# A change to a kernel

A Trainium2 kernel in raw Bass. Each change is traced through the code before it is run; then its result is given, and at the end why.

## The inputs

From the reference program:

~~~python
D_MODEL = 1024
BATCH = 1
SEQ = 256
DEPTH = 1
GLA_HEADS = 4
GLA_DK = D_MODEL // 2 // GLA_HEADS
GLA_DV = D_MODEL // GLA_HEADS
GLA_QK_W = GLA_HEADS * GLA_DK
GLA_V_W = GLA_HEADS * GLA_DV
GLA_GATE_RANK = 16
GLA_GATE_NORMALIZER = 16.0
GLA_LOG_GATE_MIN = -0.5
GLA_CHUNK = 64
SWA_HEADS = 8
SWA_KV_HEADS = 2
SWA_HEAD_DIM = 128
SWA_Q_W = SWA_HEADS * SWA_HEAD_DIM
SWA_KV_W = SWA_KV_HEADS * SWA_HEAD_DIM
SWA_WINDOW = 128
SWA_BLOCK = 128
ROPE_THETA = 10000.0
D_FF = -(-8 * D_MODEL // (3 * 256)) * 256
NORM_EPS = 1e-6
IN_SPLITS = (GLA_QK_W, GLA_QK_W, GLA_V_W, GLA_V_W, GLA_GATE_RANK, GLA_GATE_RANK,
             SWA_Q_W, SWA_KV_W, SWA_KV_W, D_MODEL, D_MODEL)
D_IN = sum(IN_SPLITS)
DEPTH_2 = 2
MLA_HEADS = 4
QK_NOPE = 128
QK_ROPE = 64
V_HEAD = 128
Q_RANK = 384
KV_RANK = 256
Q_BLOCK = 128
HG_HEADS = 4
HG_KEY = 128
HG_VAL = 128
HG_CHUNK = 64
MLA_WIDTH = MLA_HEADS * V_HEAD
HG_WIDTH = HG_HEADS * HG_VAL
HG_FDIM = HG_HEADS * HG_KEY
DENSE_FF = 2816
TOP_K = 2
def setup_inputs(seed=0):
    out = dict(first_inputs(seed))
    for name, value in second_inputs(seed + 1).items():
        if name != "x":
            out[name + "_2"] = value
    return out
def setup_inputs(seed=0):
    import zlib
    import numpy as np
    out = dict(_drawn_inputs(seed))
    spreads = {}
    factors = {'gla_gate_bias_fwd': 4.422,
     'gla_gate_bias_bwd': 2.817,
     'gla_out_norm_g': 3.125,
     'swa_q_norm_g': 3.329,
     'swa_k_norm_g': 4.454,
     'swa_sinks': 8.0,
     'q_a_norm_2': 5.192,
     'kv_a_norm_2': 4.609,
     'hg_lower_bounds_2': 8.0,
     'hg_out_norm_2': 4.821,
     'ffn_norm_2': 3.601}
    for name, (base, spread) in spreads.items():
        noise = np.random.default_rng([zlib.crc32(name.encode()), seed]).standard_normal(out[name].shape)
        drawn = base * np.exp(spread * noise) if base else spread * noise
        out[name] = __import__('jax').numpy.asarray(drawn.astype(out[name].dtype))
    for name, factor in factors.items():
        out[name] = (out[name] * factor).astype(out[name].dtype)
    return out
~~~

## The kernel

This version passes the check below. Parts that the changes do not touch are left out, as marked.

~~~python
from contextlib import ExitStack
import numpy as np
import concourse.bass as bass
from concourse import mybir
from concourse.bass import IndirectOffsetOnAxis
ALU = mybir.AluOpType
ACT = mybir.ActivationFunctionType
F32 = mybir.dt.float32
F32R = mybir.dt.float32r
I32 = mybir.dt.int32
U32 = mybir.dt.uint32
AX_X = mybir.AxisListType.X
P = 128
TOKENS = 256
T = TOKENS // P
D = 1024
# ... lines 17 to 19 left out
GLA_HEADS, GLA_DK, GLA_DV, GLA_RANK = 4, 128, 256, 16
SWA_HEADS, SWA_KV, HD, WINDOW = 8, 2, 128, 128
D_FF = 2816
Q_RANK, KV_RANK, ROPE = 384, 256, 64
MLA_HEADS, NOPE, V_HEAD = 4, 128, 128
HG_HEADS = 4
EXPERTS, EXPERT_FF = 8, 3584
LEVELS = [64, 32, 16, 8, 4, 2, 1]
LN_F_FLOOR = float(np.log(1e-30))
SLOT = 2048
SUB = 1024
BUFFERS = 4
SLOTS = 7
# ... lines 33 to 38 stand in the diff
MOE_SUBS = 2 * MOE_LOADS
FF_UNIT = 256
# ... lines 41 to 47 left out
CONST_WORDS = 0
# ... lines 49 to 55 left out
    half = HD // 2
# ... lines 57 to 59 left out
    tiles = lambda a: a.reshape(T, P, -1).transpose(1, 0, 2).reshape(P, -1)
# ... lines 61 to 76 left out
    def told(name):
        counts[name] = counts.get(name, 0) + 1
        return counts[name]
# ... lines 80 to 82 left out
    def add(name, weight, start, width, k=KD):
# ... lines 84 to 138 left out
def build(nc, A, out):
# ... lines 140 to 165 left out
        down = A[f"{weight}_down"].rearrange("(k p) n -> p k n", p=P)
# ... lines 167 to 179 left out
    for j, (_, _, piece) in enumerate(subs):
# ... lines 181 to 187 left out
    USED0, HI0, LO0 = len(subs), made["w_hi_ready"], made["w_lo_by_vector"]
    load_freed = {}
    for j, (i, _, piece) in enumerate(subs):
        load_freed[i] = lo_count[j] if piece is not None else ("w_used", j + 1)
    with ExitStack() as ctx:
        sems = {}
        def sem(name):
            if name not in sems:
                sems[name] = ctx.enter_context(nc.semaphore(name))
            return sems[name]
# ... lines 198 to 206 left out
        const_sb = sb("const_sb", CONST_WORDS)
        level_masks = ctx.enter_context(nc.sbuf_tensor("level_masks", [P, (len(LEVELS) + 1) * P], I32))
        small = sb("small_sb", 304)
        more = sb("more_sb", 256 + 256)
        bank = [ctx.enter_context(nc.psum_tensor(f"bank{i}", [P, 512], F32)) for i in range(8)]
        gemm_bank, pair_bank = bank[0:4], bank[4:8]
        def work(at, words):
            assert at + words <= WORK
            at += DENSE_SLOTS * SLOT + SCRATCH
            return arena[:, at:at + words]
# ... lines 217 to 221 left out
        def piece_of(view, piece):
            axis, start, size = piece
# ... lines 224 to 226 left out
        def raw(j):
            i, _, piece = subs[j]
# ... lines 229 to 241 left out
        def tiles(ap, t=T):
            return ap.rearrange("p (t n) -> p t n", t=t)
        def over(ap, position, size):
            ap = ap.unsqueeze(position)
            shape = list(ap.shape)
            shape[position] = size
            return ap.to_broadcast(shape)
        le, ge, gt, lt, ident, ones = (const(c) for c in ("le", "ge", "gt", "lt", "ident", "ones"))
# ... lines 250 to 252 left out
        log_lb, log_rest = const_sb[:, lb_at:lb_at + 512], const_sb[:, lb_at + 512:lb_at + 1024]
        iota, inv_freq = const("iota"), const("inv_freq")
# ... lines 255 to 260 stand in the diff
        head_ms, head_rinv = tiny(20), tiny(20)
        row_max, sink_exp, row_sum, row_rec = tiny(16), tiny(16), tiny(16), tiny(16)
        sinks = tiny(SWA_HEADS)
        position = tiny(T).bitcast(I32)
# ... lines 265 to 317 left out
        mix, n_o = h, tiles(n_bT)
        n_c_junk = scratch(4096 + 512, 1024)
# ... lines 320 to 339 stand in the diff
        expert_parts = [("gate", 0), ("up", 0)]
        for s in range(1, MOE_STEPS):
            expert_parts += [("gate", s), ("up", s), ("down", s - 1)]
        expert_parts.append(("down", MOE_STEPS - 1))
# ... lines 344 to 364 left out
        def _(sp):
            for half in range(2):
                cols = slice(half * 512, (half + 1) * 512)
                sp.dma_start(x[:, :, cols], A["x"].rearrange("a (t p) d -> p (a t) d", p=P)[:, :, cols]) \
                    .then_inc(sem(f"x_landed{half}"), 16)
            for i, (src, k, width) in enumerate(loads):
                if i >= DENSE_SLOTS:
                    sp.wait_ge(sem(load_freed[i - DENSE_SLOTS][0]), load_freed[i - DENSE_SLOTS][1])
                sp.dma_start(slot(slot_of[i], k, width), src).then_inc(sem(f"landed{slot_of[i]}"), 16)
            def load(e, i):
                sp.dma_start(slot(i % SLOTS, *expert_shape(i)), expert_source(i, e)) \
                    .then_inc(sem(f"expert_landed{i % SLOTS}"), 16)
            def freed(it, i):
                sp.wait_ge(sem("w_lo_by_vector"), it * MOE_SUBS + (LO0 + 2 * i + 2))
# ... lines 379 to 403 stand in the diff
                    sp.wait_ge(sem(load_freed[last][0]), load_freed[last][1])
# ... lines 405 to 411 stand in the diff
                with sp.Fori(1, rounds) as r:
                    for i in range(SLOTS):
# ... lines 414 to 420 stand in the diff
                    .then_inc(sem("stored"), 16)
            sp.wait_ge(sem("stored"), 16 * T)
        @block.gpsimd
        def _(pool):
            def column(dst, vec):
                pool.dma_start(dst, vec.rearrange("(k p) -> p k", p=P)).then_inc(sem("small_landed"), 16)
            def rows(dst, src, name="small_landed"):
                pool.dma_start(dst, src).then_inc(sem(name), 16)
# ... lines 429 to 446 left out
            for j, (_, _, piece) in enumerate(subs):
                if piece is not None and lo_count[j][0] == "w_lo_by_gpsimd":
# ... lines 449 to 451 left out
                    pool.tensor_tensor(buffer(w_lo_sb, j, k, n), w, buffer(w_hi_sb, j, k, n).bitcast(F32),
                                       ALU.subtract).then_inc(sem("w_lo_by_gpsimd"), 1)
            pool.wait_ge(sem("expert_gain_landed"), 16)
# ... lines 455 to 474 stand in the diff
            def three_passes(out, still, moving, start, stop):
                pe.matmul(out, still[0], moving[0], start=start, stop=False)
                pe.matmul(out, still[0], moving[1], start=False, stop=False)
                return pe.matmul(out, still[1], moving[0], start=False, stop=stop)
            def gemm(name, left=None, between={}):
                first, end = span[name]
# ... lines 481 to 495 left out
                    mm.then_inc(sem("w_used"), 1)
# ... lines 497 to 499 left out
            def whole_gemm(name, left):
                i = subs[span[name][0]][0]
                _, k_tiles, width = loads[i]
# ... lines 503 to 510 left out
                mm.then_inc(sem("w_used"), 1)
# ... lines 512 to 516 left out
            def transpose_all(name, source, k_tiles, first=0, ready={}, banks=None):
                for i in banks or range(-(-k_tiles // 2)):
# ... lines 519 to 521 left out
                    for k in range(2 * i, min(2 * i + 2, k_tiles)):
                        for t in range(T):
                            at = (k % 2) * TOKENS + t * P
                            tr = pe.transpose(b[:, at:at + P], source(k, t), ident)
# ... lines 526 to 528 left out
            def transpose_heads(name, a):
                for t in range(T):
                    b = pair(name, t)
                    for i in range(4):
                        tr = pe.transpose(b[:, i * P:(i + 1) * P], a[:, t, i * P:(i + 1) * P], ident)
# ... lines 534 to 661 left out
                def down(u, last):
                    pe.wait_ge(sem(f"{tag}_hid"), u + 1)
                    hid = [tiles(a[u % 2]) for a in (hid_hi, hid_lo)]
                    first = span[f"{tag}_down{u}"][0]
                    for i in range(2):
                        pe.wait_ge(sem(lo_count[first + i][0]), lo_count[first + i][1])
                        w = [buffer(a, first + i, 1, D) for a in (w_hi_sb, w_lo_sb)]
                        for half in range(2):
                            for t in range(T):
                                mm = three_passes(sum_bank(tag, half, t)[:, :],
                                                  [a[:, i, t * P:(t + 1) * P] for a in hid],
                                                  [a[:, 0, half * 512:(half + 1) * 512] for a in w],
                                                  u == 0 and i == 0, last and i == 1)
                            if last and i == 1 and half == 0:
                                mm.then_inc(sem("half_done"), 1)
                        mm.then_inc(sem("w_used"), 1)
# ... lines 678 to 691 left out
                            mm.then_inc(sem("w_used"), 1)
# ... lines 693 to 830 left out
            for t in range(T):
                tr = pe.transpose(b[:, t * EXPERTS:(t + 1) * EXPERTS], e_logitT[:, t * P:(t + 1) * P],
# ... lines 833 to 842 left out
            y_bank, misc = pair_bank[0:2], pair_bank[2:4]
            def take_rows(number):
                pe.wait_ge(sem("e_rows_landed"), number * 16)
                for i in range(2):
                    for k in range(4 * i, 4 * i + 4):
                        tr = pe.transpose(gemm_bank[2 + i][:, (k % 4) * CAP:(k % 4 + 1) * CAP],
                                          e_rows[:, k * P:(k + 1) * P], ident[0:CAP, 0:CAP])
                    tr.then_inc(sem("e_gathered"), 1)
            def gather():
                pe.wait_ge(sem("e_placed"), T)
                for i in range(2):
                    for k in range(4 * i, 4 * i + 4):
                        for t in range(T):
# ... lines 856 to 862 stand in the diff
                def into_hidden(kind, s):
                    b = gemm_bank[2 * (s % 2) + (kind == "up")]
                    for i in range(4):
                        w = piece(part_end[kind, s] - 4 + i)
# ... lines 867 to 869 left out
                        mm.then_inc(sem("w_used"), 1)
                def turn(s):
                    pe.wait_ge(sem("e_hid_ready"), it * MOE_STEPS + s + 1)
                    for i in range(4):
# ... lines 874 to 885 stand in the diff
                            mm = three_passes(y_bank[half][0:CAP, :], [a[:, i, :] for a in hid],
                                              [a[:, 0, half * 512:(half + 1) * 512] for a in w],
                                              s == 0 and i == 0, last)
                            if last and half == 0:
                                mm.then_inc(sem("e_y0_done"), 1)
                        mm.then_inc(sem("w_used"), 1)
# ... lines 892 to 894 left out
                for s in range(MOE_STEPS - 1):
# ... lines 896 to 921 stand in the diff
            def link(instruction):
                instruction.then_inc(sem("scalar_step"), 1)
                act.wait_ge(sem("scalar_step"), told("scalar_step"))
            act.dma_start(ident, A["const_table"][:, 0:P]).then_inc(sem("first_landed"), 16)
# ... lines 926 to 928 left out
            def squares(quarters, ready, name):
                for q in quarters:
                    half, t = divmod(q, T)
                    act.wait_ge(sem(ready[q][0]), ready[q][1])
                    cols = slice(half * 512, (half + 1) * 512)
# ... lines 934 to 942 stand in the diff
                squares(range(T), quarters, f"ss_{tag}")
                act.activation(root, ones[:, 0:T], ACT.Sqrt)
                split_to(span[gemms[1]][1] + BUFFERS)
# ... lines 946 to 951 left out
            def expert_split(it, pieces):
                for j in pieces:
                    i = j // 2
                    if j % 2 == 0:
                        act.wait_ge(sem(f"expert_landed{i % SLOTS}"),
                                    it * (16 * MOE_LOADS // SLOTS) + 16 * (i // SLOTS + 1))
                    act.wait_ge(sem("w_used"), it * MOE_SUBS + (USED0 + j - BUFFERS + 1))
                    act.activation(expert_buffer(w_hi_sb, j), expert_piece(j % MOE_SUBS), ACT.Copy) \
                        .then_inc(sem("w_hi_ready"), 1)
            def gathered_hi(number):
                for i in range(2):
                    act.wait_ge(sem("e_gathered"), number * 2 + i + 1)
                    act.activation(e_hi[:, 4 * i:4 * i + 4, :], tiles(gemm_bank[2 + i][:, 0:4 * CAP], 4), ACT.Copy) \
                        .then_inc(sem("e_hi_ready"), 1)
# ... lines 966 to 973 left out
                            act.wait_ge(sem("w_used"), j - BUFFERS + 1)
                        act.activation(buffer(w_hi_sb, j, *w.shape[1:]), w, ACT.Copy).then_inc(sem("w_hi_ready"), 1)
                    split[0] = j + 1
            def evacuate(name, parts):
                split_to(span[name][1] + BUFFERS)
                act.wait_ge(sem("w_used"), span[name][1])
                for t in range(T):
                    j = gemm_at[name] + t
                    todo = parts(t)
                    for n, (dst, lo, hi, func, scale) in enumerate(todo):
                        ins = act.activation(dst, gemm_bank[j % 4][:, lo:hi], func, scale=scale)
# ... lines 985 to 1053 left out
            def ffn(tag):
                for u in range(FFN_UNITS):
                    gate_end = span[f"{tag}_gate{u}"][1]
                    split_to(gate_end + BUFFERS)
                    act.wait_ge(sem("f_scaled"), FFN_UNITS * (tag == "f2") + u + 1)
                    if u >= 2:
# ... lines 1060 to 1065 stand in the diff
                .then_inc(sem("bounds_landed"), 16)
# ... lines 1067 to 1079 stand in the diff
            act.activation(rope_cos[:, :, 0:32], rope_cos[:, :, 0:32], ACT.Sin).then_inc(sem("sines"), 1)
            act.wait_ge(sem("sines"), told("sines"))
            for l in range(2):
# ... lines 1083 to 1117 left out
                def level_exp(n):
                    half = LEVELS[n - 1]
                    E = n_E[n % 2].rearrange("p (n s c) -> p n s c", s=2, c=half)
                    X = n_X[n % 2].rearrange("p (n s c) -> p n s c", s=2, c=half)
# ... lines 1122 to 1169 left out
            act.activation(root, ones[:, 0:T], ACT.Exp)
            for t in range(T):
                act.activation(h[:, t, :], x[:, t, :], ACT.Identity, scale=rinv[:, t:t + 1]).then_inc(sem("e_scaled"), 1)
# ... lines 1173 to 1179 stand in the diff
                    finished(("gate", s))
                    act.activation(e_silu[s % 2], gemm_bank[2 * (s % 2)][0:CAP, :], ACT.Silu) \
                        .then_inc(sem("e_silu_ready"), 1)
                def hidden_hi(s):
                    act.wait_ge(sem("e_hid_turned"), it * MOE_STEPS + s + 1)
                    act.activation(hid_hi[s % 2], misc_bank[s % 2][:, 0:4 * CAP], ACT.Copy) \
                        .then_inc(sem("e_hid_hi"), 1)
                at = BUFFERS
                for s in range(MOE_STEPS):
# ... lines 1189 to 1240 stand in the diff
            def link(instruction):
                instruction.then_inc(sem("vector_step"), 1)
                dve.wait_ge(sem("vector_step"), told("vector_step"))
# ... lines 1244 to 1248 left out
            def copy_out(name, i, dst, rows=P, width=512):
                dve.tensor_copy(dst, bank_of(name, i)[0:rows, 0:width]).then_inc(sem("pair_read"), 1)
                dve.wait_ge(sem("pair_read"), told("pair_read"))
            def mul(dst, one, two, name="vector_step"):
                dve.tensor_tensor(dst, one, two, ALU.mult).then_inc(sem(name), 1)
                dve.wait_ge(sem(name), told(name))
            def mean(dst, src, count, name):
                dve.tensor_scalar(dst, src, 1.0 / count, EPS, ALU.mult, ALU.add).then_inc(sem(name), 1)
                dve.wait_ge(sem(name), told(name))
# ... lines 1258 to 1263 left out
            def split_out(name, gain=None, banks=range(KD // 2), pieces=0):
                for i in banks:
# ... lines 1266 to 1271 left out
                    else:
                        mul(hi, b, over(gain[:, k], 2, TOKENS))
                        for n in range(2):
                            ins = dve.scalar_tensor_tensor(lo[:, n, :], b[:, n, :], gain[:, 2 * i + n:2 * i + n + 1],
# ... lines 1276 to 1280 left out
            def expert_lo(it, pieces):
                for j in pieces:
                    dve.wait_ge(sem("w_hi_ready"), it * MOE_SUBS + (HI0 + j + 1))
                    dve.tensor_tensor(expert_buffer(w_lo_sb, j), expert_piece(j % MOE_SUBS),
                                      expert_buffer(w_hi_sb, j).bitcast(F32), ALU.subtract) \
                        .then_inc(sem("w_lo_by_vector"), 1)
# ... lines 1287 to 1296 left out
            def mean_square(tag):
                if f"ss_{tag}_halves" in by_halves:
                    dve.wait_ge(sem("gemm_read"), by_halves[f"ss_{tag}_halves"])
                    dve.wait_ge(sem(f"ss_{tag}"), T)
# ... lines 1301 to 1311 stand in the diff
                split_out(f"hT_{tag}", gain_T[tag])
                mean_square(tag)
# ... lines 1314 to 1322 left out
            dve.tensor_scalar(rinv_q, rinv, GLA_DK ** -0.5, None, ALU.mult).then_inc(sem("rinv_q_ready"), 1)
# ... lines 1324 to 1451 left out
                dve.wait_ge(sem("w_used"), span[gemms[1]][1])
# ... lines 1453 to 1463 left out
                    dve.wait_ge(sem("w_used"), gate_end)
                    mul(tiles(f_gate[u % 2]), tiles(gemm_bank[2 * (u % 2)][:, :]), row, "f_scaled")
                    lo_to(min(up_end + BUFFERS, ffn_range[tag][1]))
                    dve.wait_ge(sem("w_used"), up_end)
# ... lines 1468 to 1478 left out
                        dve.wait_ge(sem("w_used"), ffn_range[tag][1])
# ... lines 1480 to 1511 left out
            for l in range(2):
# ... lines 1513 to 1651 left out
                for t in range(T):
# ... lines 1653 to 1655 left out
                    part = row_max[:, t * MLA_HEADS:(t + 1) * MLA_HEADS]
# ... lines 1657 to 1680 left out
            for t in range(T):
                ins = dve.tensor_scalar(e_logit[:, t, :], b[:, t * EXPERTS:(t + 1) * EXPERTS], rinv[:, t:t + 1], None,
# ... lines 1683 to 1694 left out
            dve.tensor_tensor(e_mask, e_oh0, e_oh1, ALU.add).then_inc(sem("e_mask_ready"), 1)
# ... lines 1696 to 1703 left out
            link(dve.scalar_tensor_tensor(e_base, over(iota[:, 0:EXPERTS], 1, T), float(MAX_ROUNDS * CAP),
                                          tiles(b[:, 0:16]), ALU.mult, ALU.add))
            dve.scalar_tensor_tensor(e_pos, e_mask, -far, tiles(b[:, 0:16]), ALU.mult, ALU.add) \
                .then_inc(sem("pair_read"), 1)
# ... lines 1708 to 1719 stand in the diff
                    link(dve.tensor_scalar(e_cntx[:, 1:2], e_cnt, float(n * CAP), None, ALU.is_gt))
# ... lines 1721 to 1738 stand in the diff
                    dve.tensor_tensor(e_hid[s % 2], e_silu[s % 2], gemm_bank[2 * (s % 2) + 1][0:CAP, :], ALU.mult) \
                        .then_inc(sem("e_hid_ready"), 1)
                def hidden_lo(s):
                    dve.wait_ge(sem("e_hid_hi"), it * MOE_STEPS + s + 1)
                    dve.tensor_tensor(hid_lo[s % 2], pair_bank[2 + s % 2][:, 0:4 * CAP], hid_hi[s % 2].bitcast(F32),
                                      ALU.subtract).then_inc(sem("e_hid_split"), 1)
                at = BUFFERS
                for s in range(MOE_STEPS):
                    if s >= 1:
                        until = part_end["gate", s] + BUFFERS + 1
                        expert_lo(it, range(at, until))
                        hidden_lo(s - 1)
                        at = until
                    until = part_end["up", s] + BUFFERS
# ... lines 1753 to 1789 stand in the diff
                dve.scalar_tensor_tensor(x[:, t, :], x[:, t, :], rinv[:, t:t + 1], fin_gain, ALU.mult, ALU.mult) \
                    .then_inc(sem("result"), 1)
_OUTS = [((1, TOKENS, D), "float32")]
def kernel(**inputs):
# ... lines 1794 to 1798 left out
    for name, value in {**inputs, "const_table": table, "level_masks": masks}.items():
        a = np.ascontiguousarray(value)
        arrays[f"in_{name}"] = a
        A[name] = nc.dram_tensor(f"in_{name}", a.shape, mybir.dt.from_np(a.dtype), kind="ExternalInput").ap()
# ... lines 1803 to 1807 left out
    for part in ("gate", "up", "down"):
# ... lines 1809 to 1816 left out
~~~

## The check

Each version is built for the chip and then run in the instruction-level simulator with its race detector on. The run must end, and the outputs must be finite and agree with the reference within bounds. A version can fail by a data race, a semaphore race, a deadlock, NaN or inf, wrong values, a read of memory that it has not written, or a refusal by the build. The simulator fills memory that was never written with NaN and refuses most reads of bytes that still belong to an earlier tile.

## Change 1, to the kernel above

~~~diff
--- before.py
+++ after.py
@@ -33,6 +33,7 @@
 DENSE_SLOTS = 4
 CAP = 128
 MAX_ROUNDS = -(-TOKENS // CAP)
+LAST = EXPERTS - 1
 FF_STEP = 512
 MOE_STEPS = EXPERT_FF // FF_STEP
 MOE_LOADS = 3 * MOE_STEPS * 2
@@ -255,6 +256,7 @@
         x, h = tiles(x_sb[:, :]), tiles(h_sb[:, :])
         left_hi, left_lo = tiles(left_hi_sb[:, :], KD), tiles(left_lo_sb[:, :], KD)
         norms = ("f0", "f1", "l0", "g0", "l1", "g1")
+        norm_number = {tag: n + 1 for n, tag in enumerate((*norms, "last"))}
         gain_T = {n: tiny(KD) for n in norms}
         c_gain = [tiny(5) for _ in range(2)]
         ss, ms, root, rinv, rinv_q = tiny(2 * T), tiny(T), tiny(T), tiny(T), tiny(T)
@@ -320,20 +322,22 @@
         e_logit, e_top, e_prob, e_mask, e_pos, e_oh0, e_oh1, e_idf = (tiles(work(16 * i, 16)) for i in range(8))
         e_idx = tiles(work(128, 16)).bitcast(U32)
         e_d, e_gate, e_cnt, e_cntx = work(144, 2), tiles(work(146, 4)), work(150, 1), work(151, 2)
-        e_rowf, e_row = tiles(work(160, 4)), work(164, 4).bitcast(I32)
+        e_rowf, e_row, e_backf, e_back_row = (tiles(work(160 + 4 * i, 4)) for i in range(4))
+        e_row, e_back_row = e_row[:, :, :].bitcast(I32), e_back_row[:, :, :].bitcast(I32)
+        e_share, e_rank, e_first = tiles(work(176, 4)), tiles(work(180, 4)), tiles(work(184, 4))
         e_rounds = work(153, 1).bitcast(I32)
         e_logitT = work(6144, TOKENS)[0:EXPERTS, :]
-        e_P = tiles(work(256, T * CAP))
-        e_base, e_pick = tiles(work(512, 16)), tiles(work(528, 16))
+        e_P, e_G = tiles(work(256, T * CAP)), tiles(work(512, T * CAP))
+        e_GT = work(768, 256)[0:CAP, :]
+        e_base, e_pick, e_number = tiles(work(192, 16)), tiles(work(208, 16)), tiles(work(224, 4))
         e_hi, e_lo = left_hi[:, :, 0:CAP], left_lo[:, :, 0:CAP]
         e_silu, e_hid = ([work(1024 * n + 512 * i, 512)[0:CAP, :] for i in range(2)] for n in (1, 2))
         e_y = work(3072, 1024)[0:CAP, :]
         e_rows = work(10240, D)[0:CAP, :]
         e_back = [h, tiles(work(8192, T * D))]
         sent = nc.dram_tensor("sent", (EXPERTS, MAX_ROUNDS, CAP, D), F32, kind="Internal").ap()
-        returned = nc.dram_tensor("returned", (EXPERTS, MAX_ROUNDS, CAP, D), F32, kind="Internal").ap()
-        sent_rows, returned_rows = (a.rearrange("e r c d -> (e r c) d") for a in (sent, returned))
-        SENT = 16 * 4
+        returned = nc.dram_tensor("returned", (LAST, CAP, D), F32, kind="Internal").ap()
+        sent_rows, returned_rows = sent.rearrange("e r c d -> (e r c) d"), returned.rearrange("e c d -> (e c) d")
         fin_gain, e_gain = work(4096, 1024), work(7168, 1024)
         block = ctx.enter_context(nc.Block())
         dma = ctx.enter_context(nc.allow_non_contiguous_dma("vectors laid over partitions, small"))
@@ -379,25 +383,38 @@
             def take_rows(it, e, r):
                 sp.wait_ge(sem("e_gathered"), it * 2)
                 sp.dma_start(e_rows, sent[e, r, :, :]).then_inc(sem("e_rows_landed"), 16)
-            def own(it, e, r, more):
+            def give_rows(e):
+                sp.wait_ge(sem("e_y_read"), e * 2 + 2)
+                sp.dma_start(returned[e - 1, :, :], e_y).then_inc(sem("rows_returned"), 16)
+            def own(it, e, r, more, give=None):
                 freed(it, 1)
                 load(e, SLOTS)
                 load(e, SLOTS + 1)
                 for i in range(SLOTS + 2, MOE_LOADS):
                     freed(it, i - SLOTS)
                     load(e, i)
+                    if give is not None and i == MOE_LOADS // 3:
+                        give()
                     if more and i == MOE_LOADS // 2:
                         sp.wait_ge(sem("e_sent"), 16 * 2 * T)
                         take_rows(it + 1, e + 1, r)
-            def one_round(r):
-                first = r * EXPERTS
-                with sp.Fori(0, EXPERTS - 1) as e:
-                    it = first + e
+            def next_first(it, e):
+                for i in range(SLOTS):
+                    freed(it, i + MOE_LOADS - SLOTS)
+                    load(e + 1, i)
+            def first_round():
+                own(0, 0, 0, True)
+                next_first(0, 0)
+                with sp.Fori(1, LAST) as e:
+                    own(e, e, 0, True, lambda: give_rows(e))
+                    next_first(e, e)
+                own(LAST, LAST, 0, False, lambda: give_rows(LAST))
+            def later_round(r):
+                with sp.Fori(0, LAST) as e:
+                    it = r * EXPERTS + e
                     own(it, e, r, True)
-                    for i in range(SLOTS):
-                        freed(it, i + MOE_LOADS - SLOTS)
-                        load(e + 1, i)
-                own(first + EXPERTS - 1, EXPERTS - 1, r, False)
+                    next_first(it, e)
+                own(r * EXPERTS + LAST, LAST, r, False)
             for i in range(SLOTS):
                 if i < DENSE_SLOTS:
                     last = max(n for n in range(len(loads)) if slot_of[n] == i)
@@ -405,7 +422,7 @@
                 else:
                     sp.wait_ge(sem("pair_read"), pair_end["mixT_1"])
                 load(0, i)
-            one_round(0)
+            first_round()
             sp.wait_ge(sem("rounds_known"), 1)
             rounds = sp.value_load(e_rounds[0:1, 0:1], min_val=1, max_val=MAX_ROUNDS)
             with sp.If(rounds > 1):
@@ -414,7 +431,7 @@
                         freed(r * EXPERTS - 1, i + MOE_LOADS - SLOTS)
                         load(0, i)
                     take_rows(r * EXPERTS, 0, r)
-                    one_round(r)
+                    later_round(r)
             for t in range(T):
                 sp.wait_ge(sem("result"), t + 1)
                 sp.dma_start(out.rearrange("a (t p) d -> p (a t) d", p=P)[:, t, :], x[:, t, :]) \
@@ -455,20 +472,21 @@
             for t in range(T):
                 pool.wait_ge(sem("e_scaled"), t + 1)
                 pool.tensor_tensor(h[:, t, :], h[:, t, :], e_gain, ALU.mult).then_inc(sem("e_tokens_ready"), 1)
-            pool.wait_ge(sem("rows_stored"), SENT)
+            pool.wait_ge(sem("rows_filled"), 16 * EXPERTS * MAX_ROUNDS)
             pool.wait_ge(sem("e_tokens_ready"), T)
             pool.wait_ge(sem("e_row_ready"), 1)
             for n in range(2):
                 for t in range(T):
-                    pool.indirect_dma_start(sent_rows, IndirectOffsetOnAxis(ap=e_row[:, 2 * n + t:2 * n + t + 1], axis=0),
+                    pool.indirect_dma_start(sent_rows, IndirectOffsetOnAxis(ap=e_row[:, n, t:t + 1], axis=0),
                                             h[:, t, :], None).then_inc(sem("e_sent"), 16)
             pool.wait_ge(sem("e_sent"), 16 * 2 * T)
             pool.wait_ge(sem("e_gathered"), 2)
-            pool.wait_ge(sem("all_stored"), 1)
+            pool.wait_ge(sem("e_back_row_ready"), 1)
+            pool.wait_ge(sem("rows_returned"), 16 * LAST)
             for t in range(T):
                 for n in range(2):
                     pool.indirect_dma_start(e_back[n][:, t, :], None, returned_rows,
-                                            IndirectOffsetOnAxis(ap=e_row[:, 2 * n + t:2 * n + t + 1], axis=0)) \
+                                            IndirectOffsetOnAxis(ap=e_back_row[:, n, t:t + 1], axis=0)) \
                         .then_inc(sem(f"e_returned{n}_{t}"), 16)
         @block.tensor
         def _(pe):
@@ -856,7 +874,7 @@
                             mm = pe.matmul(gemm_bank[2 + i][:, (k % 4) * CAP:(k % 4 + 1) * CAP],
                                            h[:, t, k * P:(k + 1) * P], e_P[:, t, :], start=(t == 0), stop=(t == T - 1))
                     mm.then_inc(sem("e_gathered"), 1)
-            def expert(it, more):
+            def expert(it, more, scatter, later=False):
                 def piece(j):
                     pe.wait_ge(sem("w_lo_by_vector"), it * MOE_SUBS + (LO0 + j + 1))
                     return [expert_buffer(a, j) for a in (w_hi_sb, w_lo_sb)]
@@ -874,12 +892,14 @@
                         tr = pe.transpose(misc[s % 2][:, i * CAP:(i + 1) * CAP], e_hid[s % 2][:, i * P:(i + 1) * P],
                                           ident[0:CAP, 0:CAP])
                     tr.then_inc(sem("e_hid_turned"), 1)
-                def down(s):
+                def down(s, chunks=range(4)):
                     pe.wait_ge(sem("e_hid_split"), it * MOE_STEPS + s + 1)
-                    if s == 0:
+                    if s == 0 and later:
+                        pe.wait_ge(sem("e_added"), it * 4 + 4)
+                    elif s == 0:
                         pe.wait_ge(sem("e_y_read"), it * 2 + 2)
                     hid = [tiles(a[s % 2], 4) for a in (hid_hi, hid_lo)]
-                    for i in range(4):
+                    for i in chunks:
                         w = piece(part_end["down", s] - 4 + i)
                         last = s == MOE_STEPS - 1 and i == 3
                         for half in range(2):
@@ -896,26 +916,47 @@
                     into_hidden("gate", s + 1)
                     turn(s)
                     into_hidden("up", s + 1)
-                    down(s)
+                    if s < MOE_STEPS - 2:
+                        down(s)
+                down(MOE_STEPS - 2, range(0, 2))
                 turn(MOE_STEPS - 1)
+                down(MOE_STEPS - 2, range(2, 3))
                 if more:
                     take_rows(it + 1)
+                down(MOE_STEPS - 2, range(3, 4))
+                if scatter:
+                    pe.wait_ge(sem("e_weighted"), (it - LAST) * T + T)
+                    for t in range(T):
+                        tr = pe.transpose(misc[1][0:CAP, t * P:(t + 1) * P], e_G[:, t, :], ident)
+                    tr.then_inc(sem("e_turned"), 1)
                 down(MOE_STEPS - 1)
+                if scatter:
+                    pe.wait_ge(sem("e_GT_ready"), it - LAST + 1)
+                    pe.wait_ge(sem("e_y0_ready"), it - LAST + 1)
+                    for t in range(T):
+                        for half in range(2):
+                            if t == 0 and half == 1:
+                                pe.wait_ge(sem("e_y1_ready"), it - LAST + 1)
+                            pe.matmul((misc, y_bank)[half][t][:, :], e_GT[:, t * P:(t + 1) * P],
+                                      e_y[:, half * 512:(half + 1) * 512], start=True, stop=True) \
+                                .then_inc(sem("e_scattered"), 1)
             pe.wait_ge(sem("e_tokens_ready"), T)
-            def one_round(r, again):
-                if again:
-                    take_rows(r * EXPERTS)
-                else:
-                    gather()
-                with pe.Fori(0, EXPERTS - 1) as e:
-                    expert(r * EXPERTS + e, True)
-                expert(r * EXPERTS + (EXPERTS - 1), False)
-            one_round(0, False)
+            def first_round():
+                gather()
+                with pe.Fori(0, LAST) as e:
+                    expert(e, True, False)
+                expert(LAST, False, True)
+            def later_round(r):
+                take_rows(r * EXPERTS)
+                with pe.Fori(0, LAST) as e:
+                    expert(r * EXPERTS + e, True, True, True)
+                expert(r * EXPERTS + LAST, False, True, True)
+            first_round()
             pe.wait_ge(sem("rounds_known"), 1)
             rounds = pe.value_load(e_rounds[0:1, 0:1], min_val=1, max_val=MAX_ROUNDS)
             with pe.If(rounds > 1):
                 with pe.Fori(1, rounds) as r:
-                    one_round(r, True)
+                    later_round(r)
         @block.scalar
         def _(act):
             told = counter()
@@ -934,9 +975,9 @@
                     act.activation(h[:, t, cols], x[:, t, cols], ACT.Square, accum_out=ss[:, q:q + 1]) \
                         .then_inc(sem(name), 1)
             def factor(tag):
-                act.wait_ge(sem(f"ms_{tag}"), 1)
-                act.activation(root, ms, ACT.Sqrt).then_inc(sem(f"root_{tag}"), 1)
-                act.wait_ge(sem(f"rinv_{tag}"), 1)
+                act.wait_ge(sem("ms_ready"), norm_number[tag])
+                act.activation(root, ms, ACT.Sqrt).then_inc(sem("root_ready"), 1)
+                act.wait_ge(sem("rinv_ready"), norm_number[tag])
             def mixed(gemms, product, ready, tag):
                 evacuate(gemms[0], into(product, 0))
                 quarters = [(ready, q + 1) for q in range(2 * T)]
@@ -1060,6 +1101,8 @@
                         act.wait_ge(sem(f"{tag}_hid"), u - 1)
                     act.activation(f_silu[u % 2], f_gate[u % 2], ACT.Silu) \
                         .then_inc(sem(f"{tag}_silu"), 1)
+                    if 1 <= u <= EXPERTS:
+                        fill_rows(EXPERTS * (tag == "f2") + u - 1)
                 split_to(ffn_range[tag][1] + BUFFERS)
             act.wait_ge(sem("pair_read"), pair_end["so"])
             act.dma_start(log_lb, A["hg_lower_bounds_2"][0:1, :].to_broadcast([P, 512])) \
@@ -1067,13 +1110,10 @@
             act.dma_start(log_rest, A["hg_lower_bounds_2"][1:2, :].to_broadcast([P, 512])) \
                 .then_inc(sem("bounds_landed"), 16)
             act.wait_ge(sem("small_landed"), SMALL_LANDED)
-            fill = over(const_sb[:, P:P + D // 2], 1, EXPERTS * MAX_ROUNDS)
-            for half in range(2):
-                cols = slice(half * (D // 2), (half + 1) * (D // 2))
-                act.dma_start(sent[:, :, :, cols].rearrange("e r c d -> c (e r) d"), fill) \
-                    .then_inc(sem("rows_stored"), 16)
-                act.dma_start(returned[:, 1:, :, cols].rearrange("e r c d -> c (e r) d"), fill[:, EXPERTS:, :]) \
-                    .then_inc(sem("rows_stored"), 16)
+            fill = over(const_sb[:, P:P + D // 2], 1, 2)
+            def fill_rows(number):
+                act.dma_start(sent[number // MAX_ROUNDS, number % MAX_ROUNDS, :, :].rearrange("c (a d) -> c a d", a=2), fill) \
+                    .then_inc(sem("rows_filled"), 16)
             ffn("f1")
             act.wait_ge(sem("angle_ready"), 2)
             link(act.activation(rope_sin[:, :, 32:64], rope_sin[:, :, 32:64], ACT.Sin))
@@ -1173,7 +1213,7 @@
             act.wait_ge(sem("e_gap"), 1)
             act.activation(e_gate[:, 1, :], e_d, ACT.Exp).then_inc(sem("e_odds"), 1)
             act.wait_ge(sem("e_odds"), told("e_odds"))
-            def expert(it, e, r, more):
+            def expert(it, more, scatter, give=None):
                 def finished(part):
                     act.wait_ge(sem("w_used"), it * MOE_SUBS + (USED0 + part_end[part]))
                 def silu(s):
@@ -1189,52 +1229,63 @@
                     until = part_end["gate", s] + BUFFERS
                     expert_split(it, range(at, until))
                     silu(s)
+                    if s == 0 and give is not None:
+                        give()
                     if s >= 1:
                         expert_split(it, range(until, until + 1))
                         until += 1
                         hidden_hi(s - 1)
                     at = until
-                expert_split(it, range(at, MOE_SUBS - 2))
+                expert_split(it, range(at, MOE_SUBS - 3))
                 hidden_hi(MOE_STEPS - 1)
-                expert_split(it, range(MOE_SUBS - 2, MOE_SUBS))
+                expert_split(it, range(MOE_SUBS - 3, MOE_SUBS - 2))
                 if more:
                     gathered_hi(it + 1)
+                expert_split(it, range(MOE_SUBS - 2, MOE_SUBS))
+                if scatter:
+                    act.wait_ge(sem("e_turned"), it - LAST + 1)
+                    act.activation(e_GT, pair_bank[3][0:CAP, 0:TOKENS], ACT.Copy).then_inc(sem("e_GT_ready"), 1)
                 if more:
-                    expert_split(it, range(MOE_SUBS, MOE_SUBS + BUFFERS - 1))
-                act.wait_ge(sem("rows_stored"), it * 32 + SENT)
+                    expert_split(it, range(MOE_SUBS, MOE_SUBS + BUFFERS))
+                if scatter:
+                    act.wait_ge(sem("e_y0_done"), it + 1)
+                    act.activation(e_y[:, 0:512], pair_bank[0][0:CAP, :], ACT.Copy).then_inc(sem("e_y0_ready"), 1)
+                    finished(("down", MOE_STEPS - 1))
+                    act.activation(e_y[:, 512:1024], pair_bank[1][0:CAP, :], ACT.Copy).then_inc(sem("e_y1_ready"), 1)
+            def copy_y(it, stored):
+                if stored is not None:
+                    act.wait_ge(sem("rows_returned"), stored)
+                act.wait_ge(sem("w_used"), it * MOE_SUBS + (USED0 + MOE_SUBS))
                 for half in range(2):
-                    if half == 0:
-                        act.wait_ge(sem("e_y0_done"), it + 1)
-                    else:
-                        finished(("down", MOE_STEPS - 1))
-                        if more:
-                            expert_split(it, range(MOE_SUBS + BUFFERS - 1, MOE_SUBS + BUFFERS))
-                    cols = slice(half * 512, (half + 1) * 512)
-                    act.activation(e_y[:, cols], pair_bank[half][0:CAP, :], ACT.Copy).then_inc(sem("e_y_read"), 1)
-                    act.wait_ge(sem("e_y_read"), it * 2 + (2 + half + 1))
-                    act.dma_start(returned[e, r, :, cols], e_y[:, cols]).then_inc(sem("rows_stored"), 16)
-            def one_round(r, again):
-                if again:
-                    expert_split(r * EXPERTS, range(BUFFERS))
+                    act.activation(e_y[:, half * 512:(half + 1) * 512], pair_bank[half][0:CAP, :], ACT.Copy) \
+                        .then_inc(sem("e_y_read"), 1)
+            def first_round():
+                gathered_hi(0)
+                expert(0, True, False)
+                expert(1, True, False, lambda: copy_y(0, None))
+                with act.Fori(2, LAST) as e:
+                    expert(e, True, False, lambda: copy_y(e - 1, e * 16 - 16))
+                expert(LAST, False, True, lambda: copy_y(LAST - 1, LAST * 16 - 16))
+            def later_round(r):
+                expert_split(r * EXPERTS, range(BUFFERS))
                 gathered_hi(r * EXPERTS)
-                with act.Fori(0, EXPERTS - 1) as e:
-                    expert(r * EXPERTS + e, e, r, True)
-                expert(r * EXPERTS + (EXPERTS - 1), EXPERTS - 1, r, False)
-            one_round(0, False)
+                with act.Fori(0, LAST) as e:
+                    expert(r * EXPERTS + e, True, True)
+                expert(r * EXPERTS + LAST, False, True)
+            first_round()
             act.wait_ge(sem("rounds_known"), 1)
             rounds = act.value_load(e_rounds[0:1, 0:1], min_val=1, max_val=MAX_ROUNDS)
             with act.If(rounds > 1):
                 with act.Fori(1, rounds) as r:
-                    one_round(r, True)
-            act.wait_ge(sem("rows_stored"), rounds * (2 * 16 * EXPERTS) + SENT)
-            act.activation(root, ones[:, 0:T], ACT.Sqrt).then_inc(sem("all_stored"), 1)
+                    later_round(r)
+            act.activation(root, ones[:, 0:T], ACT.Sqrt)
             for t in range(T):
-                act.wait_ge(sem("x_final"), t + 1)
+                act.wait_ge(sem("e_added"), rounds * (4 * EXPERTS) + (4 - 2 * T + 2 * (t + 1)))
                 act.activation(h[:, t, :], x[:, t, :], ACT.Square, accum_out=ss[:, t:t + 1]) \
                     .then_inc(sem("ss_last"), 1)
                 act.wait_ge(sem("ss_last"), told("ss_last"))
-            act.wait_ge(sem("ms_last"), 1)
-            act.activation(root, ms, ACT.Sqrt).then_inc(sem("root_last"), 1)
+            act.wait_ge(sem("ms_ready"), norm_number["last"])
+            act.activation(root, ms, ACT.Sqrt).then_inc(sem("root_ready"), 1)
         @block.vector
         def _(dve):
             told = counter()
@@ -1301,11 +1352,11 @@
                 else:
                     dve.wait_ge(sem(f"ss_{tag}"), 2 * T)
                 link(dve.tensor_tensor(ms, ss[:, 0:T], ss[:, T:2 * T], ALU.add))
-                mean(ms, ms, D, f"ms_{tag}")
+                mean(ms, ms, D, "ms_ready")
             def factor(tag):
-                dve.wait_ge(sem(f"root_{tag}"), 1)
-                dve.reciprocal(rinv, root).then_inc(sem(f"rinv_{tag}"), 1)
-                dve.wait_ge(sem(f"rinv_{tag}"), told(f"rinv_{tag}"))
+                dve.wait_ge(sem("root_ready"), norm_number[tag])
+                dve.reciprocal(rinv, root).then_inc(sem("rinv_ready"), 1)
+                dve.wait_ge(sem("rinv_ready"), norm_number[tag])
             by_halves = {"ss_f1_halves": gemm_at["wo1"] + T, "ss_g0_halves": gemm_at["wo1_0"] + T,
                          "ss_g1_halves": gemm_at["wo1_1"] + T}
             def norm(tag):
@@ -1708,12 +1759,30 @@
             dve.wait_ge(sem("pair_read"), told("pair_read"))
             dve.tensor_scalar(e_pos, e_pos, far, None, ALU.add).then_inc(sem("e_y_read"), 2)
             dve.wait_ge(sem("e_y_read"), 2)
+            def pick(dst, src):
+                for n, one_hot in enumerate((e_oh0, e_oh1)):
+                    mul(e_pick, src, one_hot)
+                    link(dve.tensor_reduce(dst[:, n, :], e_pick, AX_X, ALU.add))
             def rows_of():
-                for n, one_hot in enumerate((e_oh0, e_oh1)):
-                    mul(e_pick, e_base, one_hot)
-                    link(dve.tensor_reduce(e_rowf[:, n, :], e_pick, AX_X, ALU.add))
-                dve.tensor_copy(e_row, e_rowf[:, :, :].rearrange("p n t -> p (n t)")).then_inc(sem("e_row_ready"), 1)
+                pick(e_rowf, e_base)
+                dve.tensor_copy(e_row, e_rowf).then_inc(sem("e_row_ready"), 1)
                 dve.wait_ge(sem("e_row_ready"), 1)
+            def back_rows():
+                numbers = over(iota[:, 0:EXPERTS], 1, T)
+                pick(e_number, numbers)
+                link(dve.scalar_tensor_tensor(e_rank, e_number, -float(MAX_ROUNDS * CAP), e_rowf, ALU.mult, ALU.add))
+                link(dve.tensor_scalar(e_first, e_rank, float(CAP), None, ALU.is_lt))
+                link(dve.tensor_scalar(e_share, e_number, float(LAST), None, ALU.is_lt))
+                mul(e_first, e_first, e_share)
+                link(dve.scalar_tensor_tensor(e_backf, e_number, float(CAP), e_rank, ALU.mult, ALU.add))
+                mul(e_backf, e_backf, e_first)
+                mul(e_share, e_gate, e_first)
+                dve.tensor_copy(e_back_row, e_backf).then_inc(sem("e_back_row_ready"), 1)
+                dve.wait_ge(sem("e_back_row_ready"), 1)
+                for t in range(T):
+                    link(dve.tensor_scalar(e_prob[:, t, :], e_oh0[:, t, :], e_gate[:, 0, t:t + 1], None, ALU.mult))
+                    link(dve.scalar_tensor_tensor(e_prob[:, t, :], e_oh1[:, t, :], e_gate[:, 1, t:t + 1], e_prob[:, t, :],
+                                                  ALU.mult, ALU.add))
             def count_rounds():
                 link(dve.tensor_scalar(e_cntx[:, 0:1], e_cnt, float(CAP), 1.0, ALU.is_gt, ALU.add))
                 for n in range(2, MAX_ROUNDS):
@@ -1721,18 +1790,23 @@
                     link(dve.tensor_tensor(e_cntx[:, 0:1], e_cntx[:, 0:1], e_cntx[:, 1:2], ALU.add))
                 dve.tensor_copy(e_rounds, e_cntx[:, 0:1]).then_inc(sem("rounds_known"), 1)
                 dve.wait_ge(sem("rounds_known"), told("rounds_known"))
-            def place():
-                for t in range(T):
-                    dve.tensor_scalar(e_P[:, t, :], iota, e_pos[:, t, 0:1], None, ALU.is_equal) \
+            def place(e, number):
+                for t in range(T):
+                    dve.tensor_scalar(e_P[:, t, :], iota, e_pos[:, t, bass.ds(e, 1)], None, ALU.is_equal) \
                         .then_inc(sem("e_placed"), 1)
-                    dve.wait_ge(sem("e_placed"), t + 1)
+                    dve.wait_ge(sem("e_placed"), T * number + t + 1)
+            def weigh(e, number):
+                for t in range(T):
+                    dve.tensor_scalar(e_G[:, t, :], e_P[:, t, :], e_prob[:, t, bass.ds(e, 1)], None, ALU.mult) \
+                        .then_inc(sem("e_weighted"), 1)
+                    dve.wait_ge(sem("e_weighted"), T * number + t + 1)
             def gathered_lo(number):
                 for i in range(2):
                     dve.wait_ge(sem("e_hi_ready"), number * 2 + i + 1)
                     k = slice(4 * i, 4 * i + 4)
                     dve.tensor_tensor(e_lo[:, k, :], tiles(gemm_bank[2 + i][:, 0:4 * CAP], 4),
                                       e_hi[:, k, :].bitcast(F32), ALU.subtract).then_inc(sem("e_x_ready"), 1)
-            def expert(it, more):
+            def expert(it, e, more, scatter, fetch=None):
                 def multiply(s):
                     dve.wait_ge(sem("e_silu_ready"), it * MOE_STEPS + s + 1)
                     dve.wait_ge(sem("w_used"), it * MOE_SUBS + (USED0 + part_end["up", s]))
@@ -1753,37 +1827,63 @@
                     expert_lo(it, range(at, until))
                     multiply(s)
                     at = until
-                expert_lo(it, range(at, MOE_SUBS - 2))
+                    if s == 2 and scatter:
+                        place(e, it - LAST + 1)
+                    if s == 4 and scatter:
+                        weigh(e, it - LAST)
+                expert_lo(it, range(at, MOE_SUBS - 3))
                 hidden_lo(MOE_STEPS - 1)
+                expert_lo(it, range(MOE_SUBS - 3, MOE_SUBS - 2))
+                if more:
+                    gathered_lo(it + 1)
                 expert_lo(it, range(MOE_SUBS - 2, MOE_SUBS))
                 if more:
-                    gathered_lo(it + 1)
                     expert_lo(it, range(MOE_SUBS, MOE_SUBS + BUFFERS))
-            def one_round(r, first=False):
-                if first:
-                    place()
-                    rows_of()
-                    count_rounds()
+                if fetch is not None:
+                    fetch()
+                if scatter:
+                    for t in range(T):
+                        for half in range(2):
+                            dve.wait_ge(sem("e_scattered"), 4 * (it - LAST) + (2 * t + half + 1))
+                            part = x[:, t, half * 512:(half + 1) * 512]
+                            b = pair_bank[(2, 0)[half] + t]
+                            dve.tensor_tensor(part, part, b[:, :], ALU.add).then_inc(sem("e_added"), 1)
+                    dve.wait_ge(sem("e_added"), 4 * it + 8)
+            def fetch_rows():
+                for t in range(T):
+                    for n in range(2):
+                        dve.wait_ge(sem(f"e_returned{n}_{t}"), 16)
+                        ins = dve.scalar_tensor_tensor(x[:, t, :], e_back[n][:, t, :], e_share[:, n, t:t + 1], x[:, t, :],
+                                                       ALU.mult, ALU.add)
+                        if n == 0:
+                            link(ins)
+                    ins.then_inc(sem("e_added"), (4 * LAST + 4) // T)
+                dve.wait_ge(sem("e_added"), 4 * LAST + 4)
+            def first_round():
+                place(0, 0)
+                rows_of()
+                count_rounds()
+                expert_lo(0, range(BUFFERS))
+                gathered_lo(0)
+                back_rows()
+                with dve.Fori(0, LAST) as e:
+                    expert(e, e, True, False)
+                expert(LAST, LAST, False, True, fetch_rows)
+            def later_round(r):
                 expert_lo(r * EXPERTS, range(BUFFERS))
                 gathered_lo(r * EXPERTS)
-                with dve.Fori(0, EXPERTS - 1) as e:
-                    expert(r * EXPERTS + e, True)
-                expert(r * EXPERTS + (EXPERTS - 1), False)
-            one_round(0, True)
+                with dve.Fori(0, LAST) as e:
+                    expert(r * EXPERTS + e, e, True, True)
+                expert(r * EXPERTS + LAST, LAST, False, True)
+            first_round()
             rounds = dve.value_load(e_rounds[0:1, 0:1], min_val=1, max_val=MAX_ROUNDS)
             with dve.If(rounds > 1):
                 with dve.Fori(1, rounds) as r:
-                    one_round(r)
-            for t in range(T):
-                for n in range(2):
-                    dve.wait_ge(sem(f"e_returned{n}_{t}"), 16)
-                    ins = dve.scalar_tensor_tensor(x[:, t, :], e_back[n][:, t, :], e_gate[:, n, t:t + 1], x[:, t, :],
-                                                   ALU.mult, ALU.add)
-                    if n == 0:
-                        link(ins)
-                ins.then_inc(sem("x_final"), 1)
+                    dve.tensor_scalar(e_pos, e_pos, float(CAP), None, ALU.subtract).then_inc(sem("e_shifted"), 1)
+                    dve.wait_ge(sem("e_shifted"), r)
+                    later_round(r)
             dve.wait_ge(sem("ss_last"), T)
-            mean(ms, ss[:, 0:T], D, "ms_last")
+            mean(ms, ss[:, 0:T], D, "ms_ready")
             factor("last")
             dve.wait_ge(sem("final_gain_landed"), 16)
             for t in range(T):
~~~

### Trace

1. Hunks in diff order.
- `LAST = 7`; `norm_number` numbers the norms 1..7.
- Work area: `e_rowf, e_row, e_backf, e_back_row` at 160..176, `e_share, e_rank, e_first` at 176..188, `e_base, e_pick, e_number` at 192..228, `e_P` 256..512, `e_G` 512..768, `e_GT` 768..1024. `returned` shrinks to (7,128,1024).
- SP: `give_rows`, `own` with `give`, `first_round`, `later_round`.
- Pool: waits `rows_filled`, `e_back_row_ready`, `rows_returned`.
- PE: `down` in chunks, earlier `take_rows`, transposes of `e_G`, scatter matmuls.
- ACT: shared norm semaphores, `fill_rows`, `copy_y`, a scatter path writing `e_GT` and `e_y`.
- DVE: `back_rows`, `place`, `weigh`, `fetch_rows`, adds into `x`.

2. Work words. The new small tiles end at 228, before `e_P` at 256; `e_GT` ends at 1024, where `e_silu` starts. `e_y` keeps 3072..4096. The printed layout has no overlap.

3. Norm semaphores. Each `mean` adds one to `ms_ready`, and each factor adds one to `root_ready` and `rinv_ready`. The numbers require the executed order f0, f1, l0, g0, l1, g1, last. Most call sites are left out; the printed part agrees, with last being 7.

4. Is `sent` filled fully? D_FF 2816 over units of 256 gives 11 units. `if 1 <= u <= EXPERTS` gives numbers 0..7 for f1 and 8..15 for f2. Sixteen DMAs of 16 make 256, equal to the Pool wait `16 * EXPERTS * MAX_ROUNDS`. Source is [128,2,512] and so is the destination. The Pool scatter follows that wait, and SP reads `sent` after `e_sent` reaches 64.

5. Row arithmetic. For expert 3, rank 5: `e_rowf` = 773, `e_rank` = 773-768 = 5, `e_backf` = 389, inside 896 rows. For expert 7 or rank of at least 128, `e_first` is 0, so the row is 0 and the share 0. Returned row 0 is written, so 0 times it is finite. `e_prob` becomes the per-expert weight; unselected experts weigh 0, so the shifted `e_pos` of unselected tokens does no harm. The lines finishing `e_gate` are left out.

6. Transfer counts. DVE brings `e_y_read` to 2. `copy_y(0)` brings 4, meeting PE's wait `it * 2 + 2` at it=1 and `give_rows(1)`. At e=2, `copy_y(1, 16)` waits the first return before overwriting `e_y`. At e=7, `copy_y(6, 96)` waits six returns, and brings `e_y_read` to 16. `give_rows(7)` waits 16 and then issues the seventh return, adding up to 112, the Pool's wait. No cycle: SP issues the give after load 14, while `copy_y` stands at s=0 and needs only the previous expert finished and the returns issued in earlier experts.

7. Weight pipeline at the end of an expert. Sub-parts: gate6 68..71, up6 72..75, down5 76..79, down6 80..83. ACT enters the tail having split up to 76, then splits 77..80; 80 needs use of 76, which PE makes before `turn(6)`. Then `hidden_hi(6)`, then 81 needs use of 77. `gathered_hi` needs `take_rows`, placed after use of 78. Then 82 and 83 need 78 and 79. DVE follows the same order. This closes without a cycle.

8. Can the earlier `take_rows` hit live banks? It writes `gemm_bank[2]` and `[3]`. These held s=5, read by `silu(5)` and `multiply(5)`; `turn(5)` waited on `e_hid_ready`. s=6 uses banks 0 and 1. Clean. `e_hi` is overwritten only after transposes that PE runs behind up6.

9. Scatter banks. The `e_G` transposes go to `misc[1]`, last used by turn 5 and read before `e_hid_split`, which down5 awaited. `misc[1]` is reused after `e_GT_ready`. `y_bank[0]` and `[1]` are overwritten after `e_y0_ready` and `e_y1_ready`. DVE reads in matmul order by `4 * (it - LAST) + (2 * t + half + 1)`: misc0, y0, misc1, y1. Each reader has its own bank by then.

10. `e_added`. `fetch_rows` adds 16 twice, 32; four scatters give 36, which is `4 * it + 8` at it=7 and `it * 4 + 4` at it=8. ACT's final waits for one round are 34 and 36, and for two rounds 66 and 68 against a final 68. These agree. `h` as the Square output was last read by the fetch, before 33.

11. `place` and `weigh`. At it=7, `e_placed` goes to 4 and `e_weighted` to 2, matching PE's wait of 2. `e_P` was last read by `gather`, long ordered. In later rounds the scalar column is `bass.ds(e, 1)` with a register; it stays a [P,1] operand. The Trainium skill does not say whether such a register offset is refused.

12. Who protects `e_y` in the last expert of the first round? `give_rows(7)` issues `sp.dma_start(returned[e - 1, :, :], e_y)`, reading `e_y`. The next writer is ACT in the scatter part: `act.wait_ge(sem("e_y0_done"), it + 1)` then `act.activation(e_y[:, 0:512], ...)`. No wait for `rows_returned` at 112 stands in that path; the last one on ACT was for 96. The old `act.wait_ge(sem("rows_stored"), it * 32 + SENT)` was removed.

13. Is there an indirect order? `e_y0_done` comes from PE's down6, needing weights split by ACT and DVE. `e_turned` comes from PE after `e_weighted`. Pool does wait for 112, but its result is awaited only in DVE's `fetch_rows`, after the last `expert_lo` and outside anything ACT waits on before writing `e_y`. SP itself never waits on the return. What remains is that loads 15 and up sit behind the return on SP's queue and ACT waits for those.

14. Does the queue close it? The Trainium skill's page "DMA: Bandwidth & Descriptors" says that completion is not FIFO per issuing engine. It also says that, within one queue of one SDMA engine, a later completed descriptor means that the earlier finished reading. With both transfers spread over all 16 engines, the chip would probably have read `e_y` in time. By semaphores, which that page names as the ordering a kernel author has, the read by DMA and the write by ACT are unordered. The second half, at `finished(("down", 6))`, has the same gap.

15. Later rounds: the next `e_y` write needs `e_y0_done` of a later expert, behind PE's earlier scatter matmuls, so only the first-round transition is open.

16. Weighing. Counts, banks and weight order hold up. The one open place is the last `e_y` return against ACT's overwrite, met in the first round's last expert whatever the routing. The values would likely be right, so the forecast hangs on whether the race detector credits same-queue order; a race on `e_y` is the likeliest first failure.

Verdict before the run: it fails with a data race (chance of passing: 46 in 100).

### Result

The version passed the check. It also gave the right result on a Trainium2 chip.

## Why change 1 passed

A near version produced NaN or inf:

~~~text
NonfiniteError: returned has 30720 nan elements, 23.4375% of the runs that the gather moves
~~~

From that version to this one:

~~~diff
--- before.py
+++ after.py
@@ -34,4 +34,5 @@
 CAP = 128
 MAX_ROUNDS = -(-TOKENS // CAP)
+LAST = EXPERTS - 1
 FF_STEP = 512
 MOE_STEPS = EXPERT_FF // FF_STEP
@@ -336,7 +337,6 @@
         e_back = [h, tiles(work(8192, T * D))]
         sent = nc.dram_tensor("sent", (EXPERTS, MAX_ROUNDS, CAP, D), F32, kind="Internal").ap()
-        returned = nc.dram_tensor("returned", (EXPERTS, CAP, D), F32, kind="Internal").ap()
+        returned = nc.dram_tensor("returned", (LAST, CAP, D), F32, kind="Internal").ap()
         sent_rows, returned_rows = sent.rearrange("e r c d -> (e r c) d"), returned.rearrange("e c d -> (e c) d")
-        LAST = EXPERTS - 1
         fin_gain, e_gain = work(4096, 1024), work(7168, 1024)
         block = ctx.enter_context(nc.Block())
@@ -386,5 +386,5 @@
             def give_rows(e):
                 sp.wait_ge(sem("e_y_read"), e * 2 + 2)
-                sp.dma_start(returned[e, :, :], e_y).then_inc(sem("rows_returned"), 16)
+                sp.dma_start(returned[e - 1, :, :], e_y).then_inc(sem("rows_returned"), 16)
             def own(it, e, r, more, give=None):
                 freed(it, 1)
~~~

The place that most easily breaks is the round trip through `returned`. `give_rows(e)` runs during expert e and carries the rows of expert e-1, and `e_backf` is `e_number * CAP + e_rank`. Block n must therefore hold expert n.

`returned[e - 1, :, :]` fills blocks 0 to 6 for e = 1 to 7. `returned` has exactly `LAST` = 7 blocks, so every block is written before Pool passes `16 * LAST` = 112. Masked choices, for expert 7 or rank 128 and above, are sent to row 0 with share 0, so row 0 must be finite too.

The near version wrote `returned[e, :, :]`, that is blocks 1 to 7 of 8. Block 0 was never stored, yet both expert 0's tokens and the masked choices index it. The message fits: one gather moves 128 × 1024 = 131072 elements, and 30720 is 30 rows, 23.4375%. A zero share would not have helped, since NaN times 0 is NaN. The deciding rule, that unwritten memory is NaN, comes from the stated check and the message.

The last reuse of `e_y` has no wait for 112. Loads 15 to 41 sit behind the return on SP's queue, and ACT needs them landed before `e_y0_done`. The page "DMA: Bandwidth & Descriptors" says that a later completed descriptor implies earlier reads finished in that engine's queue. Likely this is what keeps it right.

The trace in hindsight. The forecast was wrong, at steps 14 and 16. Step 14 set out the ordering of reads that covers this very case, an earlier DMA that only has to finish reading `e_y`, and then dropped it because no semaphore stands between. The rule against relying on the queue concerns an earlier DMA's writes. Here ACT waits for full `expert_landed` counts of loads issued after `sp.dma_start(returned[e - 1, :, :], e_y)`. `e_y` spans 128 partitions, so the return uses 16 engines, and weight loads over all partitions do the same.

Step 16 then ranked this as a likely race. The run reports none, though it does not name the path that cleared it.

Step 5 said "Returned row 0 is written" without a line. Its arithmetic is right, but the claim rests on `give_rows(1)` storing to `returned[0]`, and matching that index to `e_number * CAP` was the check that mattered. Step 6 counted the returns and never said which block each one fills.

To carry over. When a producer is delayed by one iteration, match the block index it writes with the index the consumer computes, including the row used for masked entries. For reuse of a DMA's source, ask whether a later DMA on the same queue and engines, already waited for, proves the read finished.
